# A change to a kernel

A Trainium2 kernel in raw Bass. Each change is traced through the code before it is run; then its result is given, and at the end why.

## The inputs

From the reference program:

~~~python
D_MODEL = 1024
BATCH = 1
SEQ = 256
DEPTH = 2
N_MIXERS = 2
RMS_EPS = 1e-6
FFN_HIDDEN = 2816
Q_BLOCK = 128
NEG = -1e30
MLA_HEADS = 16
MLA_Q_LORA = 384
MLA_KV_LORA = 256
MLA_NOPE = 64
MLA_ROPE = 32
MLA_V = 64
ROPE_THETA = 10000.0
NSA_HEADS = 16
NSA_GROUPS = 4
NSA_QK = 64
NSA_V = 64
CMP_BLOCK = 32
CMP_STRIDE = 16
CMP_HIDDEN = 128
SEL_BLOCK = 64
SEL_TOP_N = 16
WINDOW = 512
SEL_Q_CHUNK = 16
REL_BUCKETS = 32
REL_MAX_DIST = 128
DEPTH_2 = 1
MEM_LEN = 256
DA_HEADS = 8
DA_HEAD_DIM = 64
DA_QK = DA_HEADS * 2 * DA_HEAD_DIM
DA_V = DA_HEADS * 2 * DA_HEAD_DIM
SSD_EXPAND = 2
SSD_INNER = SSD_EXPAND * D_MODEL
SSD_HEAD_DIM = 64
SSD_HEADS = SSD_INNER // SSD_HEAD_DIM
SSD_GROUPS = 4
SSD_HEADS_PER_GROUP = SSD_HEADS // SSD_GROUPS
SSD_STATE = 128
SSD_CONV = 4
SSD_CHUNK = 128
SSD_CONV_DIM = SSD_INNER + 2 * SSD_GROUPS * SSD_STATE
XA_HEADS = 4
XA_HEAD_DIM = D_MODEL // XA_HEADS
D_FF = 2816
N_BRANCH = 2
NORM_EPS = 1e-6
SUBLN_EPS = 1e-5
_drawn_inputs = setup_inputs
def setup_inputs(seed=0):
    out = dict(first_inputs(seed))
    for name, value in second_inputs(seed + 1).items():
        if name != "x":
            out[name + "_2"] = value
    return out
def setup_inputs(seed=0):
    import zlib
    import numpy as np
    out = dict(_drawn_inputs(seed))
    spreads = {}
    factors = {'ffn_norm_a': 6.445,
     'mix_norm': 7.461,
     'ffn_norm_b': 7.504,
     'final_norm': 4.202,
     'mla_q_norm': 8.0,
     'mla_kv_norm': 8.0,
     'nsa_cmp_pos_k': 8.0,
     'ffn1_pre_g_2': 3.624,
     'ffn1_post_g_2': 5.114,
     'mix_pre_g_2': 2.88,
     'mix_post_g_2': 3.973,
     'b_gate_2': 8.0,
     'da_lambda_q1_2': 5.272,
     'da_lambda_k1_2': 8.0,
     'da_subln_g_2': 6.957,
     'ssd_conv_b_2': 3.891,
     'ssd_norm_g_2': 5.429,
     'xa_pre_g_2': 5.122,
     'xa_post_g_2': 20.623,
     'mem_norm_g_2': 3.28,
     'ffn2_pre_g_2': 31.783,
     'ffn2_post_g_2': 50.424,
     'nsa_cmp_pos_v': 4.361,
     'ssd_D_2': 8.0}
    for name, (base, spread) in spreads.items():
        noise = np.random.default_rng([zlib.crc32(name.encode()), seed]).standard_normal(out[name].shape)
        drawn = base * np.exp(spread * noise) if base else spread * noise
        out[name] = __import__('jax').numpy.asarray(drawn.astype(out[name].dtype))
    for name, factor in factors.items():
        out[name] = (out[name] * factor).astype(out[name].dtype)
    return out
~~~

## The kernel

This version passes the check below. Parts that the changes do not touch are left out, as marked.

~~~python
from contextlib import ExitStack, contextmanager
import numpy as np
import concourse.bass as bass
from concourse import mybir
F32 = mybir.dt.float32
F32R = mybir.dt.float32r
ACT = mybir.ActivationFunctionType
ALU = mybir.AluOpType
AX = mybir.AxisListType
P = 128
T = 256
D = 1024
# ... lines 13 to 48 left out
VECS = {}
# ... lines 50 to 62 left out
def const_layout():
    at = 0
    for name, n in (("ident", P), ("ones", P), ("tri", P), ("mask", T), ("cos", T), ("sin", T), ("rotate", T), ("valid", 2 * N_CMP),
# ... lines 66 to 70 left out
def shape_constants():
# ... lines 72 to 77 left out
    put("ones", np.ones((P, P)))
# ... lines 79 to 87 left out
    rotate = np.ones((P, T))
# ... lines 89 to 203 left out
        engine.wait_ge(self.sem, self.n)
class Ring:
    def __init__(self, nc, ctx, w):
        def tiles(name, dt, n):
            return [ctx.enter_context(nc.sbuf_tensor(f"{name}{s}", [P, SLOT_TILES * P], dt)) for s in range(n)]
        self.raw, self.hi, self.lo = tiles("w_raw", F32, RAW), tiles("w_hi", F32R, CUT), tiles("w_lo", F32R, CUT)
        self.loaded = [ctx.enter_context(nc.semaphore(f"w_loaded{s}")) for s in range(RAW)]
        self.hi_done, self.lo_done, self.mm_done = (
            ctx.enter_context(nc.semaphore(n)) for n in ("w_hi_done", "w_lo_done", "mm_done"))
        self.source, self.first, self.chunk0, self.end, chunks = [], {}, {}, [], 0
        for name, n, tiles, per in plan():
            self.first[name], self.chunk0[name] = len(self.source), chunks
            for i in range(n):
                self.source.append((w[name], i))
                chunks += per
                self.end.append(chunks)
        self.blocks = len(self.source)
        self.left_hi = self.left_lo = None
    def size(self, n):
        return self.source[n][0].shape[2]
    def load(self, sp, n):
        if n >= self.blocks:
            return
        if n >= RAW:
            sp.wait_ge(self.lo_done, n - RAW + 1)
        ap, i = self.source[n]
        sp.dma_start(self.raw[n % RAW][:, 0:self.size(n)], ap[i]).then_inc(self.loaded[n % RAW], 16)
    def cut_hi(self, act, n):
        if n >= self.blocks:
            return
        act.wait_ge(self.loaded[n % RAW], 16 * (n // RAW + 1))
        if n >= CUT:
            act.wait_ge(self.mm_done, self.end[n - CUT])
        act.activation(self.hi[n % CUT][:, 0:self.size(n)], self.raw[n % RAW][:, 0:self.size(n)],
                       ACT.Copy).then_inc(self.hi_done, 1)
    def cut_lo(self, dve, n):
        if n >= self.blocks:
            return
        dve.wait_ge(self.hi_done, n + 1)
        dve.tensor_tensor(self.lo[n % CUT][:, 0:self.size(n)], self.raw[n % RAW][:, 0:self.size(n)],
                          self.hi[n % CUT][:, 0:self.size(n)].bitcast(F32), ALU.subtract).then_inc(self.lo_done, 1)
    def flush_hi(self, act):
        if self.left_hi is not None:
            self.cut_hi(act, self.left_hi)
            self.left_hi = None
    def flush_lo(self, dve):
        if self.left_lo is not None:
            self.cut_lo(dve, self.left_lo)
            self.left_lo = None
    def ready(self, pe, n):
        pe.wait_ge(self.lo_done, n + 1)
    def part(self, n, at, cols=P):
        return self.hi[n % CUT][:, at:at + cols], self.lo[n % CUT][:, at:at + cols]
def product(pe, out, still, moving, start, stop):
    pe.matmul(out, still[0], moving[0], start=start, stop=False)
    pe.matmul(out, still[0], moving[1], start=False, stop=False)
    return pe.matmul(out, still[1], moving[0], start=False, stop=stop)
class Pair:
    def __init__(self, hi, lo):
        self.hi, self.lo = hi, lo
    def at(self, c, t=slice(0, T)):
        return self.hi[:, c, t], self.lo[:, c, t]
def emit(nc, w, out, stop=None):
    root = ExitStack()
    uid = [0]
    in_use = []
    opening = []
    with root:
        def make(ctx):
            def sb(name, shape, dt=F32):
                uid[0] += 1
                return ctx.enter_context(nc.sbuf_tensor(f"{name}_{uid[0]}", shape, dt))
            return sb
        @contextmanager
        def scope():
            with ExitStack() as c:
                yield make(c)
        def semaphores(*names):
            uid[0] += 1
            new = [nc.alloc_semaphore(name=f"{n}_{uid[0]}") for n in names]
# ... lines 284 to 293 stand in the diff
        mm_done = ring.mm_done
        sb = make(root)
        pair = lambda s, name, n: Pair(s(name + "_hi", [P, n, T], F32R), s(name + "_lo", [P, n, T], F32R))
        h = sb("residual", [P, DC, T])
        y8 = sb("layer_out", [P, DC, T])
        xn = pair(sb, "x", DC)
        sq = sb("squares", [P, 2, T])
        h_sum = sb("sum_of_squares", [P, T])
        inv = sb("inverse_rms", [P, T])
        inv_tok = sb("inverse_rms_tokens", [P, 2])
        root_t = sb("rms", [P, T + 2])
        vecs = sb("vecs", [P, N_VEC])
        consts = sb("consts", [P, N_CONST])
        eps_t = sb("eps", [P, 2])
        EPS = {1e-6: eps_t[:, 0:1], 1e-5: eps_t[:, 1:2]}
        bank = [root.enter_context(nc.psum_tensor(f"bank{i}", [P, 512], F32)) for i in range(8)]
        def const(name):
            at, n = CONSTS[name]
            return consts[:, at:at + n]
        def vec(name, i=0, n=1):
            at, _ = VECS[name]
            return vecs[:, at + i:at + i + n]
        ident, tri = const("ident"), const("tri")
        ones = sb("ones", [P, P])[:, :]
        consts_in = root.enter_context(nc.semaphore("consts_in"))
        class Tail:
            def __init__(self, gain=None, dst=None, total=h_sum, offset=0, squares=sq):
                self.gain, self.dst, self.total, self.offset, self.sq = gain, dst, total, offset, squares
                self.semaphores = self.given, self.hi, self.added = semaphores("given", "tail_hi", "added")
            def need(self, pe, c):
                pe.wait_ge(self.added, c + 1)
            def act(self, act, m, src):
                act.wait_ge(self.given, m + 1)
                if m >= 2:
                    act.wait_ge(self.added, m - 1)
                last = act.activation(self.sq[:, m % 2, :], src, ACT.Square)
                if self.gain:
                    last = act.activation(self.dst.hi[:, m + self.offset, :], src, ACT.Copy, scale=self.gain(m))
                last.then_inc(self.hi, 1)
            def dve(self, dve, m, src):
                dve.wait_ge(self.hi, m + 1)
                if self.gain:
                    dve.scalar_tensor_tensor(out=self.dst.lo[:, m + self.offset, :], in0=src, scalar=self.gain(m),
                                             in1=self.dst.hi[:, m + self.offset, :].bitcast(F32), op0=ALU.mult,
                                             op1=ALU.subtract)
                if m == 0:
                    dve.tensor_copy(self.total[:, :], self.sq[:, 0, :]).then_inc(self.added, 1)
                else:
                    dve.wait_ge(self.added, m)
                    dve.tensor_tensor(self.total[:, :], self.total[:, :], self.sq[:, m % 2, :], ALU.add).then_inc(self.added, 1)
        class Inverse:
            def __init__(self, n, eps=1e-6, total=h_sum, out=inv, tok=None, b=7):
                self.n, self.eps, self.total, self.out, self.tok, self.bank = n, eps, total, out, tok, bank[b]
                self.root = root_t
                self.semaphores = self.summed, self.rooted, self.inverted = semaphores("summed", "rooted", "inverted")
            def pe(self, pe):
                last = pe.matmul(self.bank[:, 0:T], ones, self.total[:, :], start=True, stop=True)
                if self.tok is not None:
                    for t in range(2):
                        last = pe.matmul(self.bank[:, T + t:T + t + 1], self.total[:, t * P:(t + 1) * P], ones[:, 0:1],
                                         start=True, stop=True)
                last.then_inc(self.summed, 1)
            def act(self, act, used=None):
                act.wait_ge(self.summed, 1)
                if used:
                    act.wait_ge(used, 1)
                n = T if self.tok is None else T + 2
                act.activation(self.root[:, 0:n], self.bank[:, 0:n], ACT.Sqrt, bias=EPS[self.eps],
                               scale=1.0 / self.n).then_inc(self.rooted, 1)
            def dve(self, dve):
                dve.wait_ge(self.rooted, 1)
                last = dve.reciprocal(self.out[:, :], self.root[:, 0:T])
                if self.tok is not None:
                    last = dve.reciprocal(self.tok[:, :], self.root[:, T:T + 2])
                last.then_inc(self.inverted, 1)
                dve.wait_ge(self.inverted, 1)
        class LastTail:
            def __init__(self, tail, m, src):
                self.tail, self.m, self.src = tail, m, src
                self.semaphores = tail.semaphores
# ... lines 374 to 421 left out
        def finish_opening():
            taken, _ = take_opening()
            with block() as b:
                @b.tensor
                def _(pe):
                    for o in taken:
                        o.pe(pe)
                @b.scalar
                def _(act):
                    for o in taken:
                        o.act(act)
                @b.vector
                def _(dve):
                    for o in taken:
                        o.dve(dve)
# ... lines 437 to 483 left out
        def project(parts, leave, inverses=(), post=None, later=None, tail=None, tail_src=None, sp_first=None,
# ... lines 485 to 496 left out
            with block() as b:
                @b.sync
                def _(sp):
                    if sp_first:
                        sp_first(sp)
                    for n in range(first_n + RAW, last_n + RAW + 1):
                        ring.load(sp, n)
                if pool:
                    @b.gpsimd
                    def _(eng):
                        pool(eng)
                @b.tensor
                def _(pe):
                    if pe_first:
                        pe_first(pe)
                    for o in taken:
                        o.pe(pe)
                    side = 0
                    if len(taken) > 1:
                        side = min(3, ring.end[first_n + 1] - c0)
                        parts[0].abreast(pe, side, x_tail.need, inverses)
                    elif taken:
                        parts[0].run(pe, 0, bank[0], x_tail.need).then_inc(mm_done, 1)
                        side = 1
                    for v in inverses if len(taken) < 2 else ():
                        v.pe(pe)
                    for i, (p, j) in enumerate(chunks):
                        if i < side:
                            continue
                        if i >= 4:
                            pe.wait_ge(left, i - 3)
                        for work in pe_at.get(i, ()):
                            work(pe)
                        p.run(pe, j, bank[i % 4]).then_inc(mm_done, 1)
                    for work in pe_at.get(end + 1, ()):
                        work(pe)
                @b.scalar
                def _(act):
                    for o in taken:
                        o.act(act)
                    ring.flush_hi(act)
                    for k, v in enumerate(inverses):
                        v.act(act, inverses[k - 1].inverted if k else None)
                    if act_first:
                        act_first(act)
                    for i in range(len(chunks)):
                        if post:
                            post(act, i, left, posted)
                        if i in tails and i < end:
                            t, m = tails[i]
                            t.act(act, m, tail_src(i))
                        if i == len(chunks) - 1:
                            ring.left_hi = ends[i] + CUT
                        elif i in ends:
                            ring.cut_hi(act, ends[i] + CUT)
                        for work in act_at.get(i, ()):
                            work(act)
                @b.vector
                def _(dve):
# ... lines 556 to 588 left out
        def ffn(name, y=None, next_gain=None):
# ... lines 590 to 601 left out
            with scope() as s:
# ... lines 603 to 607 left out
                with block() as b:
                    @b.sync
                    def _(sp):
                        loads = FC - RAW
                        with sp.Fori(0, loads // RAW) as t:
                            for j in range(RAW):
                                i = t * RAW + j
                                sp.wait_ge(ring.lo_done, i + (gu0 + 1))
                                sp.dma_start(ring.raw[raw_i(j)][:, :],
                                             w[name + "_gu"][bass.ds(i + RAW, 1)].rearrange("a p c -> (a p) c")
                                             ).then_inc(ring.loaded[raw_i(j)], 16)
                        for n in range(gu0 + RAW + loads // RAW * RAW, dn0 + 2 * DC + RAW):
                            ring.load(sp, n)
                        if name == "ffn_a0":
                            sp.wait_ge(consts_in, 16)
                    @b.tensor
                    def _(pe):
# ... lines 625 to 676 left out
                    def _(act):
# ... lines 678 to 709 left out
                    def _(dve):
# ... lines 711 to 770 left out
        def add_and_store(y, gain, factor):
# ... lines 772 to 774 left out
            with block() as b:
                @b.tensor
                def _(pe):
                    y_tail.need(pe, DC - 1)
                    one.pe(pe)
                @b.scalar
                def _(act):
                    for o in taken:
                        o.act(act)
                    one.act(act)
                @b.vector
                def _(dve):
                    for o in taken:
                        o.dve(dve)
                    one.dve(dve)
                    def add(c):
                        dve.wait_ge(normed, c + 1)
                        dve.scalar_tensor_tensor(out=h[:, c, :], in0=y[:, c, :], scalar=factor, in1=h[:, c, :],
                                                 op0=ALU.mult, op1=ALU.add).then_inc(out_ready, 1)
                    for c in range(DC + 1):
                        if c < DC:
                            dve.scalar_tensor_tensor(out=y[:, c, :], in0=y[:, c, :], scalar=gain(c), in1=inv[:, :],
                                                     op0=ALU.mult, op1=ALU.mult).then_inc(normed, 1)
                        if 0 <= c - 1 < DC:
                            add(c - 1)
                @b.sync
                def _(sp):
                    for c in range(DC):
                        sp.wait_ge(out_ready, c + 1)
                        sp.dma_start(out[:, c, :], h[:, c, :]).then_inc(stored, 16)
                    sp.wait_ge(stored, 16 * DC)
        class GroupNorm:
# ... lines 807 to 823 left out
            def sums(self, c):
                def pe(pe):
                    pe.wait_ge(self.squared, c + 1)
                    g = c // self.chunks
                    for t in range(2):
                        last = pe.matmul(bank[4 + t][:, g:g + 1], self.sqs[:, c % self.buffers, t * P:(t + 1) * P],
                                         ones[:, 0:1], start=c % self.chunks == 0, stop=c % self.chunks == self.chunks - 1)
# ... lines 831 to 899 left out
        def attention(jobs, oT, scale=1.0, causal=True, plain=False):
# ... lines 901 to 910 left out
            with scope() as s:
# ... lines 912 to 918 left out
                with block() as b:
                    @b.gpsimd
                    def _(pool):
                        pool.memset(zero[:, :], 0.0).then_inc(d_step, 1)
                    @b.tensor
                    def _(pe):
# ... lines 925 to 969 left out
                    def _(dve):
# ... lines 971 to 1002 left out
                            if 0 <= j - 1 < n:
                                weigh(j - 1)
                            if 0 <= j - 4 < n:
                                leave(j - 4)
                    @b.scalar
                    def _(act):
                        ring.flush_hi(act)
                        def exps(j):
                            if j >= NP:
                                act.wait_ge(t_ready, j - NP + 1)
                            for i, (q, at, keys) in enumerate(rows):
                                act.wait_ge(s_max, 2 * j + i + 1)
                                act.activation(pr[:, j % NP, at:at + keys], sc[:, j % 2, at:at + keys], ACT.Exp,
                                               bias=nm[:, j % 2, i:i + 1], scale=-1.0,
                                               accum_out=sm[:, j % NP, i:i + 1]).then_inc(exp_done, 1)
                        def copies(j):
                            act.wait_ge(t_ready, j + 1)
                            if j >= NT:
                                act.wait_ge(v_done, j - NT + 1)
                            act.activation(pt[:, j % NT, :], bank[2 + j % 2][:, 0:width], ACT.Copy).then_inc(pt_ready, 1)
                        def leave(j):
                            for chunk in chunks_of(j):
                                act.wait_ge(o_ready, chunk + 1)
                                act.activation(oT[:, chunk, :] if plain else oT.hi[:, chunk, :], bank[4 + chunk % 4][:, 0:T],
                                               ACT.Copy).then_inc(o_done if plain else o_hi, 1)
                        for j in range(n + 3):
                            if j < n:
                                exps(j)
                            if 0 <= j - 2 < n:
                                copies(j - 2)
                            if 0 <= j - 3 < n:
                                leave(j - 3)
        def times(dve, dst, o, r=inv, factor=1.0):
            if factor == 1.0:
                return dve.tensor_tensor(dst, o, r[:, :], ALU.mult)
            return dve.scalar_tensor_tensor(out=dst, in0=o, scalar=factor, in1=r[:, :], op0=ALU.mult, op1=ALU.mult)
        def times_tok(dve, dst, o, r=inv_tok):
            for t in range(2):
                last = dve.tensor_scalar(dst[:, t, :], o[:, t, :], r[:, t:t + 1], None, ALU.mult)
            return last
        def add_to_h(dve, steps, i, o, posted):
            return dve.tensor_tensor(h[:, i, :], o, h[:, i, :], ALU.add)
        def to_residual(name, src, k, next_gain):
            project([Part(name, "f", src.at, k, DC)], add_to_h, tail=Tail(next_gain, xn), tail_src=lambda i: h[:, i, :])
        gain = lambda name: (lambda c: vec(name, c))
        class FirstTail:
            def __init__(self):
                self.tail = Tail(gain("ffn_a0"), xn)
                self.semaphores = [*self.tail.semaphores, *semaphores("x_in_0", "x_in_1")]
                self.x_in = self.semaphores[-2:]
            def pe(self, pe):
                pass
            def act(self, act):
                act.wait_ge(self.x_in[0], 32)
                for m in range(DC):
                    if m == DC // 2:
                        ring.cut_hi(act, 0)
                        act.wait_ge(self.x_in[1], 16)
                    self.tail.act(act, m, h[:, m, :])
                ring.cut_hi(act, 1)
                ring.left_hi = 2
            def dve(self, dve):
                dve.wait_ge(self.x_in[0], 32)
                dve.wait_ge(self.x_in[1], 16)
                dve.sem_inc(self.tail.given, DC)
                for m in range(DC):
                    if m == DC - 2:
                        ring.cut_lo(dve, 0)
                    self.tail.dve(dve, m, h[:, m, :])
                ring.left_lo = 1
        def start():
            first = FirstTail()
            half = slice(0, DC // 2), slice(DC // 2, DC)
            with block() as b:
                @b.sync
                def _(sp):
                    sp.dma_start(vecs[:, :], w["vecs"]).then_inc(first.x_in[0], 16)
                    sp.dma_start(h[:, half[0], :], w["xT"][:, half[0], :]).then_inc(first.x_in[0], 16)
                    sp.dma_start(h[:, half[1], :], w["xT"][:, half[1], :]).then_inc(first.x_in[1], 16)
                    for n in range(2):
# ... lines 1083 to 1093 stand in the diff
        def mla(next_gain):
            with scope() as s:
                q = s("q", [P, HEADS, T])
                k = s("k", [P, HEADS, T])
                v = s("v", [P, 2, D])
                with scope() as s2:
                    c_in = s2("latents", [P, 5, T])
                    cn = pair(s2, "latents", 5)
                    k_rope = s2("k_rope", [P, T])
                    tmp = s2("tmp", [P, 2, T])
                    kv_sum = s2("kv_sum", [P, T])
                    inv_kv = s2("inv_kv", [P, T])
                    q_sum = s2("q_sum", [P, T])
                    kv_squares = s2("kv_squares", [P, 2, T])
                    tail_q = Tail(lambda c: vec("cq", c), cn, total=q_sum)
                    tail_kv = Tail(lambda c: vec("ckv", c), cn, total=kv_sum, offset=3, squares=kv_squares)
                    def leave(dve, steps, i, o, posted):
                        if i < 5:
                            return times(dve, c_in[:, i, :], o)
                        turned = i - 5
                        if not turned:
                            dve.wait_ge(steps.left, i)
                        last = dve.tensor_tensor(tmp[:, turned, :], o, const(("cos", "sin")[turned]), ALU.mult)
                        if turned:
                            steps.step(dve, last)
                            steps.step(dve, dve.tensor_tensor(tmp[:, 0, :], tmp[:, 0, :], tmp[:, 1, :], ALU.add))
                            last = times(dve, k_rope[:, :], tmp[:, 0, :])
                        return last
                    project([Part("mla_in", "f", xn.at, DC, 7)], leave, inverses=[Inverse(D)],
                            tail={0: (tail_q, 0), 1: (tail_q, 1), 2: (tail_q, 2), 3: (tail_kv, 0), 4: (tail_kv, 1)},
                            tail_src=lambda i: c_in[:, i, :])
                    rotate = s2("rotate", [P, T])
                    def leave(dve, steps, i, o, posted):
                        if i < HEADS:
                            if i == 0:
                                steps.step(dve, dve.tensor_tensor(rotate[:, :], inv[:, :], const("rotate"), ALU.mult))
                            return times(dve, q[:, i, :], o, rotate)
                        if i < HEADS + 8:
                            m = i - HEADS
                            for half in range(2):
                                rows = slice(64 * half, 64 * half + 64)
                                last = dve.tensor_tensor(k[0:MLA_NOPE, 2 * m + half, :], o[rows, :], inv_kv[rows, :], ALU.mult)
                            return last
                        m = i - HEADS - 8
                        return times_tok(dve, v[:, :, m * 256:(m + 1) * 256], o)
                    def post(act, i, left, posted):
                        if i < HEADS:
                            act.activation(k[MLA_NOPE:P, i, :], k_rope[MLA_NOPE:P, :], ACT.Copy)
                    kv_at = lambda c: cn.at(3 + c)
                    project([Part("mla_uq", "f", cn.at, 3, 16), Part("mla_uk", "f", kv_at, 2, 8),
                             Part("mla_uv", "t", kv_at, 2, 4, 256)], leave, post=post,
                            inverses=[Inverse(MLA_Q, total=q_sum),
                                      Inverse(MLA_KV, total=kv_sum, out=inv_kv, tok=inv_tok, b=6)])
                oT = pair(s, "heads_out", DC)
                jobs = []
                for hd in range(HEADS):
                    c, r = hd // 2, 64 * (hd % 2)
                    jobs.append(dict(
                        scores=[(q[:, hd, :], k[:, hd, :])],
                        add=const("mask"), first=True, last=True, evict=hd % 2 == 1,
                        outs=[(c, r, 64, lambda kb, hd=hd: v[:, kb, hd * 64:hd * 64 + 64])]))
                attention(jobs, oT, scale=(MLA_NOPE + MLA_ROPE) ** -0.5)
                to_residual("mla_o", oT, DC, next_gain)
        def nsa(next_gain):
            with scope() as s:
                qT = s("q", [P, DC, T])
                k_s = s("k_sel", [P, NSA_GROUPS, T])
                k_w = s("k_win", [P, NSA_GROUPS, T])
                v_s = s("v_sel", [P, 2, 256])
                v_w = s("v_win", [P, 2, 256])
                gates = s("gates", [P, 2, 48])
                bias = s("bias", [P, HEADS, T])
                vcm = s("v_cmp", [N_CMP, NSA_GROUPS, 64])
                pTc = s("probsT_cmp", [N_CMP, HEADS, T])
                with scope() as s2:
                    kc2, vc2 = y8[:, 0:NSA_GROUPS, :], y8[:, NSA_GROUPS:2 * NSA_GROUPS, :]
                    rel = s2("rel_bias", [REL_BUCKETS + 1, HEADS])
                    ext = s2("bias_by_distance", [HEADS, TOEP])
                    tmp = s2("tmp", [P, 2, T])
                    w1 = s2("w1", [P, 2, 16, P])
# ... lines 1174 to 1176 left out
                    def sp_first(sp):
                        sp.dma_start(rel[0:REL_BUCKETS, :], w["rel_bias"]).then_inc(rel_in, 16)
                        sp.dma_start(rel[REL_BUCKETS:REL_BUCKETS + 1, :],
                                     w["consts"][0:1, CONSTS["ones"][0]:CONSTS["ones"][0] + HEADS]).then_inc(rel_in, 16)
# ... lines 1181 to 1218 left out
                    def post(act, i, left, posted):
                        if i in doubled:
                            n = doubled.index(i)
                            act.wait_ge(left, i + 1)
                            dst, _, half = place(i)
# ... lines 1224 to 1375 left out
        def two_branches(next_gain):
            with scope() as s:
                mixed = y8
                with scope() as s2:
# ... lines 1380 to 1393 left out
                    with block() as b:
                        @b.vector
                        def _(dve):
                            steps = Steps(d_step)
                            at, _ = VECS["lam"]
                            dve.tensor_tensor(prod[:, :], vecs[0:64, at:at + 4:2], vecs[0:64, at + 1:at + 4:2], ALU.mult).then_inc(lam, 1)
                            dve.tensor_scalar(g_sub[:, :], vec("subln"), 1.0 - LAM_INIT, None, ALU.mult)
                            dve.wait_ge(lam, 3)
                            for i in range(2):
                                steps.step(dve, dve.tensor_tensor(neg_lam[:, i:i + 1], ex[:, 1:2], ex[:, 0:1], ALU.subtract))
                            dve.tensor_scalar(neg_lam[:, :], neg_lam[:, :], LAM_INIT, None, ALU.subtract)
                        @b.tensor
                        def _(pe):
                            pe.wait_ge(lam, 1)
                            pe.matmul(bank[0][:, 0:2], ones[0:64, :], prod[:, :], start=True, stop=True).then_inc(lam, 1)
                        @b.scalar
                        def _(act):
                            act.wait_ge(lam, 2)
                            act.activation(ex[:, :], bank[0][:, 0:2], ACT.Exp).then_inc(lam, 1)
# ... lines 1413 to 1548 left out
        def scan(s, xs, y, bcT, dt_raw):
# ... lines 1550 to 1563 left out
            with block() as b:
                @b.scalar
                def _(act):
                    steps = Steps(step_a)
                    steps.step(act, act.activation(a_neg[:, :], vec("A_log", 0, H), ACT.Exp))
                    act.wait_ge(dt_ok, 1)
                    steps.step(act, act.activation(u[:, 1], u[:, 1], ACT.Exp))
                    act.activation(u[:, 1], u[:, 1], ACT.Ln, bias=1.0).then_inc(dt_ok, 1)
                    act.wait_ge(cs_ok, 2)
                    act.activation(decay[:, :], decay[:, :], ACT.Exp).then_inc(cs_ok, 1)
                @b.vector
                def _(dve):
# ... lines 1576 to 1609 left out
                def _(pe):
                    for j in range(8):
                        t, c4 = divmod(j, 4)
                        if j >= 4:
                            pe.wait_ge(cp, j - 3)
                        for i in range(4):
                            last = pe.transpose(bank[j % 4][:, i * P:(i + 1) * P], xs[:, 4 * c4 + i, t * P:(t + 1) * P], ident)
                        last.then_inc(tr, 1)
                        if j == 3:
                            pe.wait_ge(dt_ok, 3)
                            for t2 in range(2):
                                pe.matmul(bank[7][:, t2 * H:(t2 + 1) * H], tri, adt[:, t2, :], start=True, stop=True)
                            pe.matmul(bank[7][:, 2 * H:3 * H], ones, adt[:, 0, :], start=True, stop=True).then_inc(cs_ok, 1)
                    for g in range(SSD_GROUPS):
                        last = pe.transpose(bank[4][:, g * P:(g + 1) * P], bcT[:, g, 0:P], ident)
                    last.then_inc(tr, 1)
                    for t in range(2):
                        for g in range(SSD_GROUPS):
                            last = pe.matmul(bank[5 + t][:, g * P:(g + 1) * P], bcT[:, g, t * P:(t + 1) * P],
                                             bcT[:, SSD_GROUPS + g, t * P:(t + 1) * P], start=True, stop=True)
                        last.then_inc(cb_ok, 1)
                    pe.wait_ge(cp, 9)
                    pe.wait_ge(stt, 1)
                    for g in range(SSD_GROUPS):
                        pe.matmul(bank[g][:, :], bt[:, g, :], st[:, g * 512:(g + 1) * 512], start=True, stop=True).then_inc(stt, 1)
# ... lines 1635 to 1640 left out
            with block() as b:
# ... lines 1642 to 1646 left out
                def _(pool):
                    for k in range(quads):
                        c = bcT[:, SSD_GROUPS + k // 2, P:T]
                        wide = bass.AP(c.tensor, c.offset, [c.ap[0], [0, Q], [1, P]])
                        pool.wait_ge(carry, k + 1)
                        pool.tensor_tensor(cs1[:, k % NB, :, :], cs1[:, k % NB, :, :], wide, ALU.mult)
                        pool.wait_ge(l_ok, k + 1)
                        decayed_scores(pool, k, 1).then_inc(c_ok, 1)
                @b.tensor
                def _(pe):
# ... lines 1657 to 1686 left out
                def _(dve):
                    def minus(k):
                        dve.wait_ge(seg_ok, k + 1)
                        if k >= NB:
                            dve.wait_ge(y_ok, k - NB + 1)
                        for t in range(2):
                            if t == 1:
                                dve.wait_ge(carry, k + 1)
                            for i in range(Q):
                                hd = Q * k + i
                                dve.tensor_scalar(seg[:, k % NB, t, i, :], bank[2 * (k % 2) + t][:, i * P:(i + 1) * P],
                                                  neg_cs[:, t, hd:hd + 1], 0.0, ALU.add, ALU.min).then_inc(seg_min, 1)
                    def masked(k):
                        dve.wait_ge(l_ok, k + 1)
                        decayed_scores(dve, k, 0).then_inc(m_ok, 1)
                    def leave(k):
                        dve.wait_ge(y_ok, k + 1)
                        for i in range(2):
                            c = 2 * k + i
                            dve.scalar_tensor_tensor(out=y[:, c, :], in0=xs[:, c, :], scalar=vec("ssd_D", c),
                                                     in1=bank[4 + 2 * (k % 2) + i][:, 0:T], op0=ALU.mult,
                                                     op1=ALU.add).then_inc(y_out, 1)
                    for k in range(quads + 3):
                        if k < quads:
                            minus(k)
                        if 0 <= k - 1 < quads:
                            masked(k - 1)
                        if 0 <= k - 3 < quads:
                            leave(k - 3)
                @b.scalar
                def _(act):
                    for k in range(quads):
                        act.wait_ge(seg_ok, k + 1)
                        if k >= NB:
                            act.wait_ge(y_ok, k - NB + 1)
                        act.activation(cs1[:, k % NB, :, :], bank[2 * (k % 2) + 1][:, :].rearrange("p (i c) -> p i c", i=Q),
                                       ACT.Exp).then_inc(carry, 1)
                        act.wait_ge(seg_min, 8 * (k + 1))
                        act.activation(seg[:, k % NB, :, :, :], seg[:, k % NB, :, :, :], ACT.Exp).then_inc(l_ok, 1)
        def cross_attention(next_gain):
            with scope() as s:
                q = s("q", [P, DC, T])
                k = s("k", [P, DC, T])
                v = s("v", [P, 2, D])
                with scope() as s2:
                    mem = s2("memory", [P, DC, T])
                    mn = pair(s2, "memory", DC)
                    m_in, = semaphores("memory_in")
                    def sp_first(sp):
                        sp.dma_start(mem[:, :, :], w["memT"]).then_inc(m_in, 16)
                    norm = GroupNorm(s2, mem, mn, lambda c: vec("mem", c), DC, 1, 1e-6)
                    between = ({}, {}, {})
                    norm.into(between, [5] * DC, 6, per=4)
                    def leave(dve, steps, i, o, posted):
                        if i < DC:
                            return times(dve, q[:, i, :], o, factor=XA_HEAD_DIM ** -0.5)
                        if i < 2 * DC:
                            return dve.tensor_copy(k[:, i - DC, :], o)
                        return dve.tensor_copy(v[:, :, (i - 2 * DC) * 256:(i - 2 * DC + 1) * 256], o)
                    def act_first(act):
                        act.wait_ge(m_in, 16)
                        for c in range(DC):
                            norm.square(c)(act)
                    project([Part("xa_q", "f", xn.at, DC, DC), Part("xa_k", "f", mn.at, DC, DC, need=norm.need),
                             Part("xa_v", "t", mn.at, DC, 4, 256)], leave,
                            inverses=[Inverse(D)], sp_first=sp_first, act_first=act_first, between=between)
                oT = pair(s, "heads_out", DC)
                jobs = []
                for hd in range(XA_HEADS):
                    jobs.append(dict(
                        scores=[(q[:, 2 * hd + i, :], k[:, 2 * hd + i, :]) for i in range(2)], add=None,
                        first=True, last=True, evict=True,
                        outs=[(2 * hd + i, 0, P, lambda kb, c=2 * hd + i: v[:, kb, c * P:(c + 1) * P]) for i in range(2)]))
                attention(jobs, oT, causal=False)
                project([Part("xa_o", "f", oT.at, DC, DC)], lambda dve, steps, i, o, posted: dve.tensor_copy(y8[:, i, :], o),
                        tail=Tail(), tail_src=lambda i: y8[:, i, :])
                opening.append(AddNormed(opening[-1].tail, gain("xa_post"), 1.0, next_gain))
        def ffn_post(name, post, next_gain):
            ffn(name, y8)
            if next_gain:
                opening.append(AddNormed(opening[-1].tail, gain(post), 0.5, next_gain))
            else:
                add_and_store(y8, gain(post), 0.5)
        def ffn_final(name, next_gain):
            ffn(name)
            opening.append(FinalNorm(opening[-1].tail, gain("final"), 1.0, next_gain))
        stages = [
            ("start", start),
            ("ffn_a0", lambda: ffn("ffn_a0", None, gain("mix0"))),
            ("mla", lambda: mla(gain("ffn_b0"))),
            ("ffn_b0", lambda: ffn("ffn_b0", None, gain("ffn_a1"))),
            ("ffn_a1", lambda: ffn("ffn_a1", None, gain("mix1"))),
            ("nsa", lambda: nsa(gain("ffn_b1"))),
            ("final", lambda: ffn_final("ffn_b1", gain("ffn1_pre"))),
            ("ffn1", lambda: ffn_post("ffn1", "ffn1_post", gain("mix_pre"))),
            ("mix", lambda: two_branches(gain("xa_pre"))),
            ("xa", lambda: cross_attention(gain("ffn2_pre"))),
            ("ffn2", lambda: ffn_post("ffn2", "ffn2_post", None)),
        ]
        for name, stage in stages:
            stage()
            if stop == name and name != "ffn2":
                finish_opening()
                stored, = semaphores("stored")
                with block() as b:
                    @b.sync
                    def _(sp):
# ... lines 1794 to 1799 stand in the diff
    import concourse.bacc as bacc
    from concourse.bass_utils import run_bass_kernel_spmd
    nc = bacc.Bacc("TRN2", target_bir_lowering=False, num_devices=1)
    arrays = lay_out({k: np.asarray(v) for k, v in inputs.items()})
    w = {n: nc.dram_tensor(f"in_{n}", a.shape, mybir.dt.from_np(a.dtype), kind="ExternalInput").ap() for n, a in arrays.items()}
    w["scratch"] = nc.dram_tensor("bias_rows", [P, HEADS, T], F32, kind="Internal").ap()
    out = nc.dram_tensor("out_dram", (P, DC, T), F32, kind="ExternalOutput").ap()
    emit(nc, w, out)
    r = run_bass_kernel_spmd(nc, [{f"in_{n}": a for n, a in arrays.items()}], core_ids=[0])
    got = r.results[0]["out_dram"]
    return np.ascontiguousarray(got.transpose(2, 1, 0)).reshape(1, T, D)
~~~

## The check

Each version is built for the chip and then run in the instruction-level simulator with its race detector on. The run must end, and the outputs must be finite and agree with the reference within bounds. A version can fail by a data race, a semaphore race, a deadlock, NaN or inf, wrong values, a read of memory that it has not written, or a refusal by the build. The simulator fills memory that was never written with NaN and refuses most reads of bytes that still belong to an earlier tile.

## Change 1, to the kernel above

~~~diff
--- before.py
+++ after.py
@@ -284,10 +284,13 @@
             in_use.extend(new)
             return new
         def recycle():
+            if len(in_use) < MANY:
+                return
             kept = [x for o in opening for x in o.semaphores]
             nc.clear_and_free_semaphores([x for x in in_use if x not in kept])
             nc.all_engine_barrier()
             in_use[:] = kept
+        MANY = 80
         def block():
             return nc.Block(no_gpsimd_drain=True)
         ring = Ring(nc, root, w)
@@ -1083,11 +1086,9 @@
                         ring.load(sp, n)
                     sp.dma_start(consts[:, :], w["consts"]).then_inc(consts_in, 16)
                     ring.load(sp, 2)
-                @b.gpsimd
-                def _(pool):
-                    pool.memset(ones, 1.0)
                 @b.vector
                 def _(dve):
+                    dve.memset(ones, 1.0)
                     for i, e in enumerate((1e-6, 1e-5)):
                         dve.memset(eps_t[:, i:i + 1], e)
             opening.append(first)
@@ -1794,6 +1795,7 @@
                         sp.dma_start(out, h[:, :, :]).then_inc(stored, 16)
                         sp.wait_ge(stored, 16)
                 break
+            print("SEMS", name, len(in_use))
             if name != "ffn2":
                 recycle()
 def kernel(**inputs):
~~~

### Trace

1. Hunks in order.
 - `recycle()` gains `if len(in_use) < MANY: return`, and `MANY = 80` is set after it. This touches the semaphores in `in_use`, their clearing and freeing, and the `nc.all_engine_barrier()` that follows.
 - In `start()`, `pool.memset(ones, 1.0)` leaves the gpsimd queue and becomes `dve.memset(ones, 1.0)`, ahead of the two `eps_t` memsets. `ones` is [128, 128] F32 in SBUF.
 - A `print("SEMS", name, len(in_use))` runs at build time before `recycle()`.

2. Names. `MANY` is a local of `emit`, read by a closure. `recycle` is first called in the `for name, stage in stages` loop, long after `MANY = 80` has run, so it is bound. The print emits no instruction.

3. Legality of the new memset. `ones = sb("ones", [P, P])[:, :]` is an SBUF access pattern, and VectorE writes SBUF; its neighbours are already `dve.memset` on the same engine. The bytes of `ones` and `eps_t` are disjoint, so no order among the three is needed. The removed gpsimd block held no wait or increment, so nothing goes with it.

4. Readers of `ones`. The first printed kind is `pe.matmul(self.bank[:, 0:T], ones, self.total[:, :], ...)` in `Inverse.pe`, plus `ones[:, 0:1]`. Could PE read before VectorE has finished? After `start`, `in_use` holds `FirstTail`'s five semaphores and any allocated in left-out setup lines; if the count is below 80, there is no barrier from `recycle`. Any remaining order comes from the end of `nc.Block(no_gpsimd_drain=True)` or from data. `total` is produced by `Tail.dve` in a later block on the same VectorE queue, after the memset, and PE waits on `added`. The Trainium skill describes the VectorE queue as strict FIFO and says a held op starts after the previous pipeline empties, though it warns that this is not a visibility fence. Many operations lie between the two, and `added` fires on completion of instructions far later in that queue.

5. Does a block end order engines without `recycle`? Inside `mla`, the first `project` writes `k_rope` on VectorE and the next block's `post` reads it on ScalarE with `act.activation(k[MLA_NOPE:P, i, :], k_rope[MLA_NOPE:P, :], ACT.Copy)`, with no wait in `post`. Likewise `v` is written by one block and read by `attention`'s PE lambdas, while `attention` receives no `left` semaphore. No `recycle` runs between those blocks, so the passing kernel depends on block exit for VectorE, ScalarE and PE, unless waits in the left-out lines of `attention` cover `v`. The same mechanism covers `eps_t`, read by ScalarE's `Sqrt` bias, and `ones`.

6. Exception: the option name says gpsimd is not drained. Which Pool work could cross a stage boundary? The old `ones` memset was such a case, and it has moved. `attention` has `pool.memset(zero[:, :], 0.0).then_inc(d_step, 1)`. In `scan`, the last Pool work carries `.then_inc(c_ok, 1)`; its consumers are left out, and `scan` is called within a stage with no recycle immediately after its block. The `pool` argument of `project` is left out too. No printed Pool write stays unsignalled at a stage end.

7. Semaphore values. Could a skipped clear leave an old count that satisfies a new wait? `semaphores()` allocates new ones each time with `nc.alloc_semaphore`, and freed ones come back only after `clear_and_free_semaphores`. A skipped recycle leaves old names allocated and unused. When a recycle does run, `kept` still holds those in `opening`, so the `given`, `hi` and `added` of the pending tail survive. `ring.*` and `consts_in` are not made by `semaphores()`, so they never enter the list.

8. Does the pool of semaphores run out? The skill gives 256 per NeuronCore, some reserved. A stage may begin with at most 79 held, then add its own. For `mla` the printed part is two Tails (6), three `Inverse` (9), a third Tail (3), and the unseen ones of three `project` calls and `attention`. Around 40 is plausible. The largest stage, `two_branches`, is mostly left out. With 79 carried, it would need well over 100 new ones to reach 256, unless the allocator's share is much smaller. The exact total cannot be formed.

9. DMA across the lost barrier. `consts` is awaited by `sp.wait_ge(consts_in, 16)` in `ffn_a0`; `vecs` and `h` by `x_in` at 32 and 16 on ScalarE and VectorE. The ring loads have their own `loaded` semaphores. None relied on `recycle`.

10. Weighing. No printed line shows a lost order or a stale count. The riskiest new access is PE reading `ones` after the barrier is skipped, closed by `added` from later VectorE work and by the block exit that `k_rope` already needs. The remaining risk is a refusal for lack of semaphores in the largest stage. The forecast is a pass.

Verdict before the run: it passes the check (chance of passing: 72 in 100).

### Result

The version passed the check.

## Why change 1 passed

A near version failed with a data race:

~~~text
RaceCondition: Single-core race (core 0)
READ(ones_13) without proper synchronization with prior op WRITE(ones_13) which is Pool instruction #5, but this READ is only synchronized with Pool instructions through #4.
Prior Instruction I-61 :  PL Memset out=[dt.float32@ones_13_set:[[128, 128], [1, 128]]] mode=Const constant=1065353216 
Current Instruction I-196 :  PE Matmult wait:S[added_14]>=8 out=[dt.float32@bank7_set:[[512, 128], [1, 256]]] in=[dt.float32@sum_of_squares_6_set:[[256, 128], [1, 256]], dt.float32@ones_13_set:[[128, 128], [1, 128]]] start_tensor_calc=True stop_tensor_calc=True tile_size=(128, 128) tile_position=(0, 0)  update:S[summed_17]++1
~~~

From that version to this one:

~~~diff
--- before.py
+++ after.py
@@ -1087,9 +1087,7 @@
                     sp.dma_start(consts[:, :], w["consts"]).then_inc(consts_in, 16)
                     ring.load(sp, 2)
-                @b.gpsimd
-                def _(pool):
-                    pool.memset(ones, 1.0)
                 @b.vector
                 def _(dve):
+                    dve.memset(ones, 1.0)
                     for i, e in enumerate((1e-6, 1e-5)):
                         dve.memset(eps_t[:, i:i + 1], e)
~~~

The weak spot is `ones` once `recycle` can return before `nc.all_engine_barrier()`. In the original kernel that barrier, run after `start`, stood between the Pool memset and the PE reads. Blocks are built with `no_gpsimd_drain=True`, and the message shows that Pool work is then not ordered for a later reader.

The near version shares the early return; only the engine of the memset differs. Its message names the pair: Pool `Memset` I-61, which is Pool instruction #5, and PE `Matmult` I-196, which reads `ones_13` and was synchronised with Pool only through #4. I-196 did wait, on `S[added_14]>=8`, but `added` is incremented by VectorE, which had not itself waited for the Pool memset, so it carries no order for that memset.

With `dve.memset(ones, 1.0)` the same wait covers the write. `Tail.dve` ends each of eight steps with `.then_inc(self.added, 1)`, all later on the VectorE queue than the memset, and the Trainium skill calls that queue strict FIFO. `eps_t` is covered too: ScalarE waits on `summed`, which PE raises after `added`.

The rule comes from the message and the code: a wait on increments that an engine's compute instructions carry orders that engine's compute work up to them, plus what that engine had itself waited for.

On a chip. No chip run of this version is shown, and a pass in the simulator leaves that open.

The trace in hindsight. The forecast was right. Step 4 decided it: `total` comes from VectorE after the memset and PE waits on `added`.

Step 5 is false in "so the passing kernel depends on block exit" for `k_rope`: in that block ScalarE first runs `v.act(act, inverses[k - 1].inverted if k else None)`, and `inverted` is raised by VectorE after it wrote `k_rope`. Step 10 repeats it: "the block exit that `k_rope` already needs".

The counts 5, 6, 9 and 3 recount correctly. Step 8's semaphore total was a guess; the pass settles that the build did not run out. Steps 5, 6 and 8 touch left-out lines: `attention`'s PE waits, `scan`'s consumers, `two_branches`.

To carry over. When a barrier becomes conditional, list the compute reads and writes it ordered and find, for each first later access that conflicts with one, what still orders it: a semaphore wait that leads back, directly or through what another engine had itself waited for, to an increment carried by that instruction, by a later compute instruction of its engine or by a drain after it, or a barrier or block exit that drains its engine; here Pool writes need particular care, since the blocks skip the gpsimd drain.
